# Output-projection input staging after the last attention pair: sample columns split in one batched pass, first prompt rows moved earlier, and the o_hi/o_lo counts renumbered

A Trainium2 kernel in raw Bass, reviewed for correctness before it was run.

## The reference

~~~python
import jax, jax.numpy as jnp
from jax import lax
import numpy as np
D_MODEL = 1024
BATCH = 1
SEQ = 1024
DEPTH = 2
DEC_BATCH = 8
DEC_SEQ = 1
PAST_LEN = 512
PAGE_SIZE = 128
N_A = DEPTH // 2
N_B = DEPTH - N_A
N_HEADS = 16
HEAD_DIM = D_MODEL // N_HEADS
CONV_W = 3
D_FF = -(-8 * D_MODEL // (3 * 256)) * 256
Q_BLOCK = 128
ALPHA = (2 * DEPTH) ** 0.25
BETA = (8 * DEPTH) ** -0.25
LN_EPS = 1e-5
ATTN_SCALE = HEAD_DIM ** -0.5
FORGET_BIAS = 3.0
kernel_name = "yoco_shortconv_fox_decoder_step"
def _layer_norm(x, g, b):
    xf = x.astype(jnp.float32)
    mu = jnp.mean(xf, axis=-1, keepdims=True)
    var = jnp.mean(jnp.square(xf - mu), axis=-1, keepdims=True)
    return ((xf - mu) * lax.rsqrt(var + LN_EPS) * g.astype(jnp.float32) + b.astype(jnp.float32)).astype(x.dtype)
def _swiglu(x, w_gu, w_down):
    g, u = jnp.split(x @ w_gu, 2, axis=-1)
    return (jax.nn.silu(g) * u) @ w_down
def _short_conv(x, hist, w_in, conv_w, w_out):
    T = x.shape[1]
    b_gate, c_gate, h = jnp.split(x @ w_in, 3, axis=-1)
    u = c_gate * h
    ext = jnp.concatenate([hist.astype(u.dtype), u], axis=1)
    z = conv_w[CONV_W - 1] * ext[:, CONV_W - 1:CONV_W - 1 + T]
    for j in range(CONV_W - 1):
        z = z + conv_w[j] * ext[:, j:j + T]
    y = (b_gate * z) @ w_out
    return y, ext[:, -(CONV_W - 1):]
def _shared_kv(x, kv_w, f_w, f_b):
    Bn, T, _ = x.shape
    k, v = jnp.split(x @ kv_w, 2, axis=-1)
    k = k.reshape(Bn, T, N_HEADS, HEAD_DIM)
    v = v.reshape(Bn, T, N_HEADS, HEAD_DIM)
    logf = jax.nn.log_sigmoid((x @ f_w + f_b).astype(jnp.float32))
    return k, v, logf
def _attend(q, k, v, cum_q, cum_kT, q_pos):
    s = jnp.einsum("bqhd,bkhd->bhqk", q, k).astype(jnp.float32) * ATTN_SCALE
    s = s + jnp.swapaxes(cum_q, 1, 2)[..., None] - cum_kT[:, :, None, :]
    k_pos = jnp.arange(k.shape[1])
    s = jnp.where(k_pos[None, :] <= q_pos[:, None], s, -jnp.inf)
    p = jax.nn.softmax(s, axis=-1).astype(v.dtype)
    return jnp.einsum("bhqk,bkhd->bqhd", p, v)
def _fox_prompt(x, q_w, o_w, k, v, cum):
    Bn, T, _ = x.shape
    nb = T // Q_BLOCK
    q = (x @ q_w).reshape(Bn, nb, Q_BLOCK, N_HEADS, HEAD_DIM).swapaxes(0, 1)
    cq = cum.reshape(Bn, nb, Q_BLOCK, N_HEADS).swapaxes(0, 1)
    cum_kT = jnp.swapaxes(cum, 1, 2)
    def block(args):
        qb, cqb, i = args
        return _attend(qb, k, v, cqb, cum_kT, i * Q_BLOCK + jnp.arange(Q_BLOCK))
    o = lax.map(block, (q, cq, jnp.arange(nb)))
    o = o.swapaxes(0, 1).reshape(Bn, T, D_MODEL)
    return o @ o_w
def _fox_sample(x, q_w, o_w, k_all, v_all, cum_all):
    Bn, T, _ = x.shape
    L = k_all.shape[1]
    q = (x @ q_w).reshape(Bn, T, N_HEADS, HEAD_DIM)
    o = _attend(q, k_all, v_all, cum_all[:, L - T:], jnp.swapaxes(cum_all, 1, 2), L - T + jnp.arange(T))
    return o.reshape(Bn, T, D_MODEL) @ o_w
def _trunk(x, conv_hist, past, a_w_in, a_conv_w, a_w_out, b_w_q, b_w_o, kv_w, f_w, f_b,
           ffn_w_gu, ffn_w_down, ln_g, ln_b):
    new_hist = []
    for l in range(DEPTH):
        if l < N_A:
            y, h = _short_conv(x, conv_hist[l], a_w_in[l], a_conv_w[l], a_w_out[l])
            new_hist.append(h)
        else:
            j = l - N_A
            if j == 0:
                k_new, v_new, logf_new = _shared_kv(x, kv_w, f_w, f_b)
                if past is None:
                    k_all, v_all, logf_all = k_new, v_new, logf_new
                else:
                    pk, pv, plf = past
                    k_all = jnp.concatenate([pk.astype(k_new.dtype), k_new], axis=1)
                    v_all = jnp.concatenate([pv.astype(v_new.dtype), v_new], axis=1)
                    logf_all = jnp.concatenate([plf.astype(jnp.float32), logf_new], axis=1)
                cum = lax.cumsum(logf_all, axis=1)
            if past is None:
                y = _fox_prompt(x, b_w_q[j], b_w_o[j], k_all, v_all, cum)
            else:
                y = _fox_sample(x, b_w_q[j], b_w_o[j], k_all, v_all, cum)
        x = _layer_norm(ALPHA * x + y, ln_g[l, 0], ln_b[l, 0])
        x = _layer_norm(ALPHA * x + _swiglu(x, ffn_w_gu[l], ffn_w_down[l]), ln_g[l, 1], ln_b[l, 1])
    return x, k_new, v_new, logf_new.astype(k_new.dtype), jnp.stack(new_hist)
def setup_inputs(seed: int = 0) -> dict:
    key = jax.random.key(seed)
    ks = jax.random.split(key, 20)
    n_pages = PAST_LEN // PAGE_SIZE
    n_used = DEC_BATCH * n_pages
    n_pool = (5 * n_used + 3) // 4
    def nrm(k, shape, s):
        return jax.random.normal(k, shape, jnp.float32) * s
    page_table = jax.random.permutation(ks[0], n_pool)[:n_used].reshape(DEC_BATCH, n_pages).astype(jnp.int32)
    d_inv = D_MODEL ** -0.5
    return {
        "x_prompt": nrm(ks[1], (BATCH, SEQ, D_MODEL), 1.0),
        "x_sample": nrm(ks[2], (DEC_BATCH, DEC_SEQ, D_MODEL), 1.0),
        "cache_k": nrm(ks[3], (n_pool, PAGE_SIZE, N_HEADS, HEAD_DIM), 1.0),
        "cache_v": nrm(ks[4], (n_pool, PAGE_SIZE, N_HEADS, HEAD_DIM), 1.0),
        "cache_logf": jax.nn.log_sigmoid(FORGET_BIAS + nrm(ks[5], (n_pool, PAGE_SIZE, N_HEADS), 1.0)),
        "state_conv": nrm(ks[6], (N_A, DEC_BATCH, CONV_W - 1, D_MODEL), 1.0),
        "page_table": page_table,
        "a_w_in": nrm(ks[7], (N_A, D_MODEL, 3 * D_MODEL), d_inv),
        "a_conv_w": nrm(ks[8], (N_A, CONV_W, D_MODEL), CONV_W ** -0.5),
        "a_w_out": nrm(ks[9], (N_A, D_MODEL, D_MODEL), BETA * d_inv),
        "b_w_q": nrm(ks[10], (N_B, D_MODEL, D_MODEL), d_inv),
        "b_w_o": nrm(ks[11], (N_B, D_MODEL, D_MODEL), BETA * d_inv),
        "kv_w": nrm(ks[12], (D_MODEL, 2 * D_MODEL), d_inv),
        "f_w": nrm(ks[13], (D_MODEL, N_HEADS), d_inv),
        "f_b": FORGET_BIAS + nrm(ks[14], (N_HEADS,), 0.1),
        "ffn_w_gu": nrm(ks[15], (DEPTH, D_MODEL, 2 * D_FF), d_inv),
        "ffn_w_down": nrm(ks[16], (DEPTH, D_FF, D_MODEL), BETA * D_FF ** -0.5),
        "ln_g": 1.0 + nrm(ks[17], (DEPTH, 2, D_MODEL), 0.02),
        "ln_b": nrm(ks[18], (DEPTH, 2, D_MODEL), 0.02),
    }
def reference(x_prompt, x_sample, cache_k, cache_v, cache_logf, state_conv, page_table,
              a_w_in, a_conv_w, a_w_out, b_w_q, b_w_o, kv_w, f_w, f_b,
              ffn_w_gu, ffn_w_down, ln_g, ln_b):
    hist0 = jnp.zeros((N_A, x_prompt.shape[0], CONV_W - 1, D_MODEL), x_prompt.dtype)
    y_prompt, k_prompt, v_prompt, logf_prompt, conv_prompt = _trunk(
        x_prompt, hist0, None, a_w_in, a_conv_w, a_w_out, b_w_q, b_w_o, kv_w, f_w, f_b,
        ffn_w_gu, ffn_w_down, ln_g, ln_b)
    db = x_sample.shape[0]
    past_k = cache_k[page_table].reshape(db, -1, N_HEADS, HEAD_DIM)
    past_v = cache_v[page_table].reshape(db, -1, N_HEADS, HEAD_DIM)
    past_lf = cache_logf[page_table].reshape(db, -1, N_HEADS)
    y_sample, k_sample, v_sample, logf_sample, conv_sample = _trunk(
        x_sample, state_conv, (past_k, past_v, past_lf), a_w_in, a_conv_w, a_w_out, b_w_q, b_w_o,
        kv_w, f_w, f_b, ffn_w_gu, ffn_w_down, ln_g, ln_b)
    return (y_prompt, y_sample, k_prompt, v_prompt, logf_prompt, conv_prompt,
            k_sample, v_sample, logf_sample, conv_sample)
_drawn_inputs = setup_inputs
def setup_inputs(seed=0):
    import zlib
    import numpy as np
    out = dict(_drawn_inputs(seed))
    spreads = {}
    factors = {'cache_logf': 3.489}
    for name, (base, spread) in spreads.items():
        noise = np.random.default_rng([zlib.crc32(name.encode()), seed]).standard_normal(out[name].shape)
        drawn = base * np.exp(spread * noise) if base else spread * noise
        out[name] = __import__('jax').numpy.asarray(drawn.astype(out[name].dtype))
    for name, factor in factors.items():
        out[name] = (out[name] * factor).astype(out[name].dtype)
    return out
~~~

## The kernel before

This version passed the check below.

Parts that the change does not touch are left out, as marked.

~~~python
from contextlib import ExitStack
import numpy as np
import concourse.bass as bass
from concourse import mybir
from concourse.alu_op_type import AluOpType as ALU
F32 = mybir.dt.float32
F32R = mybir.dt.float32r
BF16 = mybir.dt.bfloat16
I32 = mybir.dt.int32
ACT = mybir.ActivationFunctionType
AX = mybir.AxisListType.X
P = 128
D = 1024
KB = D // P
TP = 1024
NS = 8
T = TP + NS
NCH = 3
CH = T // NCH
TB = TP // P
H = 16
DH = 64
DFF = 2816
FB = DFF // P
FG = FB // 2
PAGE = 128
PPB = 4
NPAST = PAGE * PPB
DEPTH = 2
ALPHA = float((2 * DEPTH) ** 0.25)
EPS = 1e-5
QSCALE = DH ** -0.5
MASKED = 1e30
WR = 3
WCOLS = KB * P
TC = 86
NTC = T // TC
BPC = CH // TC
DBANKS = 4
YR = 4
SCOL = 256
VSUM = 384
HIST = 2
CONV_STEPS = 8
R_STATE, R_CONV, R_G, R_B = 0, NS * HIST, NS * HIST + 3, NS * HIST + 3 + 2 * DEPTH
NROWS = R_B + 2 * DEPTH
SLOTS = {"in": 0, "out": 6, "ffn0": 14, "f": 41, "kvq": 42, "o": 66, "ffn1": 74}
UNITS = {"in": 0, "out": 6, "ffn0": 14, "f": 18, "kvq": 19, "o": 43, "ffn1": 51}
STEPS = TB // 2
PAIR = 2 * STEPS
CUT = 5
# ... lines 52 to 59 left out
AFTER_PROJ = Pieces(range(CUT), range(CUT, KB))
AFTER_DOWN = Pieces((), range(KB))
LN_PIECES = (AFTER_PROJ, AFTER_DOWN) * DEPTH
LN_MEAN = ((3, 4, 5), (0, 7, 4)) * DEPTH
LN_VAR = ((6, 6, 6), (1, 7, 5)) * DEPTH
LN_BC = ((3, 4, 5), (2, 3, 6)) * DEPTH
VCOL = 400
LN_COUNTS = {"r": 0, "mean": NCH, "cent": NCH * KB, "q": NCH * KB, "s2": 2 * NCH, "dsum": 3 * NCH, "rsb": 0,
             "var": NCH, "sd": NCH, "rstd": 6 * NCH, "diag": NCH, "bc": NCH,
             "t": NCH * KB, "y": NCH * KB // 2, "hi": NCH * KB, "lo": NCH * KB // 2, "lod": NCH * KB // 2}
TAIL = (1, 4, 7)
TAIL_ORDER = (0, 2, 1, 3, 5, 4, 6, 7)
OBANK = (0, 4)
LAST = FG - 1
FFN_COUNTS = {"down": LAST * KB * NCH, "sum": LAST * KB * NCH, "res": KB}
HALF = T // 2
HC = HALF // 2
KH = KB // 2
WQ = KH * P
NP = 2 * LAST
MULTS = 7
BANK_A, BANK_C, BANK_E = (3, 4), (5, 6), (0, 1)
M_N1K1, M_N1K2, M_S2, M_S1, M_S3, M_N2K2, M_S4 = range(MULTS)
T_2, T_1, T_4, T_3 = range(4)
GATED = 8
FORMED = 12
PAIR_COUNTS = {"wsum": 4 * NP, "whigh": MULTS * NP, "wlow": MULTS * NP, "made": 2 * MULTS * NP, "saved": 6 * NP,
               "formed": (GATED + FORMED) * LAST, "gate": 4 * LAST, "tsum": 4, "phigh": 4 + FG, "plow": 4 + FG, "whole": 1}
ALONE = (0, KB - 1)
IN_BANKS = ((0, 1, 2), (2, 7, 3))
PART = (1, 2, 0)
IN_PAIRS = 3 * (KB // 2 - 1)
TURN_BANK = (3, 4, 5, 6, 7, 1, 2, 3, 4, 5, 6, 7, 3, 4, 5, 6, 7)
def turned_ahead(h):
    return max((j + 1 for j in range(h) if TURN_BANK[j] == TURN_BANK[h]), default=0)
IN_AT = [0]
for _h in range(2 * TB + 1):
    IN_AT.append(IN_AT[-1] + (3 if _h in (TB, TB + 1, 2 * TB) else 2))
LANDED = {"a": 0, "b": 1, "z0": 2, "z1": 3, "z2": 4, "zout": 5}
IN_COUNTS = {"wsum": 4 * IN_PAIRS, "whigh": MULTS * IN_PAIRS, "wlow": MULTS * IN_PAIRS, "made": 2 * MULTS * IN_PAIRS,
# ... lines 100 to 102 left out
LANDED_COUNTS = {"a": 32 * LAST, "b": 32 * LAST, "z0": 16 * 5, "z1": 16 * 5, "z2": 16, "zout": 16 * (FG + 1)}
# ... lines 104 to 128 left out
def build(nc, a):
    ctx = ExitStack()
    with ctx:
        def sem(name):
            return ctx.enter_context(nc.semaphore(name))
        base = (nc.sbuf_base + 31) // 32 * 32
        WIDE = KB * T * 4
        X_AT = base
        XH_AT = X_AT + WIDE
        XL_AT = XH_AT + WIDE
        ZH_AT = XL_AT + WIDE
        ZL_AT = ZH_AT + WIDE
        Z_END = ZL_AT + WIDE
        W_AT = Z_END + 3 * KB * 512
        M_AT = W_AT + 2 * WR * WCOLS * 4
        ROW = T * 4
# ... lines 145 to 154 left out
        xl = Area(XL_AT).put("xl", [P, KB, T], F32R)
        zh = Area(ZH_AT).put("zh", [P, KB, T], F32R)
        zl = Area(ZL_AT).put("zl", [P, KB, T], F32R)
        wa = Area(W_AT)
        whi = wa.put("whi", [P, WR, WCOLS], F32R)
# ... lines 160 to 176 left out
        credit_cells = ma.put("credit_cells", [P, 20], F32)
        osm = ma.put("osm", [P, KB, NS], F32)
        opast = ma.put("opast", [P, NS, KB], F32)
        onew = ma.put("onew", [P, KB, NS], F32)
# ... lines 181 to 213 left out
        ELO_AT = ZL_AT + 5 * ROW
# ... lines 215 to 276 left out
        PAGES_AT = ka.at
# ... lines 278 to 281 left out
        SC_AT = ka.at
# ... lines 283 to 302 left out
        OS = 4
        oa = Area(ZL_AT + 6 * ROW)
        oe = [oa.put(f"oe{e}", [P, TP], F32) for e in range(2)]
        ost = Area(XH_AT + OS * TP * 4).put("ost", [P, TP], F32)
        otmp = Area(ZL_AT + 6 * ROW - 2 * 2 * P * 4).put("otmp", [DH, 2, 2 * P], F32)
        assert oa.at <= Z_END
# ... lines 309 to 323 left out
        rbc = Area(SC_AT + PPB * NS * H * 4).put("rbc", [P, 2, 2 * P], F32)
        oraw = Area(XH_AT).put("oraw", [P, OS, TP], F32)
        ya = Area(ZH_AT + 2 * ROW)
        yrow = ya.put("yrow", [P, YR, D], F32)
        ps = ctx.enter_context(nc.psum_tensor("ps", [P, 8, 512], F32))
        q_t = nc.dram_tensor("q_t", [KB, 2, P, TP], F32, kind="Internal").ap()
        v_t = nc.dram_tensor("v_t", [KB, P, 2, TB * 2 * DH], F32, kind="Internal").ap()
        k_t = nc.dram_tensor("k_t", [KB, P, T], F32, kind="Internal").ap()
        o_t = nc.dram_tensor("o_t", [KB, P, TP], F32, kind="Internal").ap()
        ccum = nc.dram_tensor("ccum", [H, TP], F32, kind="Internal").ap()
        q_new = nc.dram_tensor("q_new", [NS, D], F32, kind="Internal").ap()
        bz_t = nc.dram_tensor("bz_t", [KB, P, T], F32, kind="Internal").ap()
        z_t = [nc.dram_tensor(f"z_t{l}", [FB, P, T], F32, kind="Internal").ap() for l in range(DEPTH)]
        credit_t = nc.dram_tensor("credit_t", [2, 4], F32, kind="Internal").ap()
# ... lines 338 to 400 left out
        sm = {k: sem(f"sm_{k}") for k in
              ("lgd", "prod", "sc", "qk", "qk2", "col", "tsc", "tlg", "sst", "slf", "soft", "exp", "pn",
               "pt", "pst", "pe", "mul", "o", "ofull", "osum", "done")}
        kp_in = [sem(f"kp_in{g}") for g in range(PPB)]
        qb_in = [sem(f"qb_in{j}") for j in range(2)]
        vp_in = [sem(f"vp_in{j}") for j in range(2)]
        o_in = [(landed[i], 16 + next((IN_COUNTS[k] + LANDED_COUNTS[k] for k, j in LANDED.items() if j == i), 0)) for i in range(KB - 1)]
        o_hi = sem("o_hi")
        o_lo = sem("o_lo")
        def apart(eng):
            eng.wait_ge(const_done, 1)
        block = ctx.enter_context(nc.Block())
        @block.sync
        def _(sp):
            def load(n, off, src, freed, dst=None):
                s = off % WR
                if freed is not None:
                    done, count = freed
                    count = count if isinstance(count, int) else sp.to_reg(count)
                    apart(sp)
                    sp.wait_ge(done, count)
                dst = wraw[:, s, :] if dst is None else dst
                sp.dma_start(dst.rearrange("p (k n) -> p k n", k=KB), src).then_inc(w_loaded[s], 16)
            def first_weights(j):
                load(j, j, w_in[:, :, (1, 2, 0)[j] * D:(1, 2, 0)[j] * D + P], None)
# ... lines 426 to 471 left out
            def load_ffn(l):
# ... lines 473 to 476 left out
                def gate_up(n, f, q, freed):
                    load(n, n, gu[:, :, f * P + q * DFF:(f + 1) * P + q * DFF], freed)
                def after(done, count):
                    count = count if isinstance(count, int) else sp.to_reg(count)
                    apart(sp)
                    sp.wait_ge(done, count)
                def pair(i, q):
                    for m in range(2):
                        sp.dma_start(pair_w[q]["load"][m].rearrange("p (k n) -> p k n", k=KB),
                                     gu[:, :, bass.ds((2 * i + 2 + m) * P + q * DFF, P)]).then_inc(p["ab"[q]], 16)
                def store_z(grp, src):
                    sp.dma_start(z_t[l][bass.ds(2 * grp, 2), :, :].rearrange("f p t -> p f t"), src[:, :, :]).then_inc(p["zout"], 16)
                def load_z(grp):
                    k = 2 if grp == FG - 3 else grp % 2
# ... lines 491 to 557 left out
            def load_kvq(it, m, keys):
# ... lines 559 to 566 left out
                if m == 0:
                    src = w_kv[:, :, bass.ds(it * P + D, P)]
                elif keys:
                    src = w_kv[:, :, bass.ds((2 * it + m - 1 - KB) * P, P)]
                else:
                    src = w_q[:, :, bass.ds((2 * it + m - 1) * P, P)]
                load(n0 + 3 * it + m, n0 + m, src, freed, dst)
            def load_sample(it, j):
                for g in range(PPB):
# ... lines 576 to 596 left out
            load_sample(KB - 1, 1)
            def load_q(b, e, q, done):
                for half in range(2):
                    sp.dma_start(f32(q[half * DH:(half + 1) * DH, :]),
                                 q_t[bass.ds(b, 1), half, e * DH:(e + 1) * DH, :].rearrange("a p t -> (a p) t")).then_inc(done, 16)
            def load_k(b, e, k, done):
                ksrc = k_t[bass.ds(b, 1), e * DH:(e + 1) * DH, 0:TP].rearrange("a p t -> (a p) t")
                for half in range(2):
                    sp.dma_start(k[half * DH:(half + 1) * DH, :], ksrc).then_inc(done, 16)
            def load_cum(b, e, cum, done):
                sp.dma_start(cum[:, :], ccum[bass.ds(2 * b + e, 1), :].to_broadcast([P, TP])).then_inc(done, 16)
            def load_qk(b, e):
                load_q(b, e, qa[e], qk_in[e])
# ... lines 610 to 686 left out
            for m in range(KB - 1):
                if m >= OS:
                    sp.wait_ge(o_lo, m - OS + 1)
                sp.dma_start(oraw[:, m % OS, :], o_t[m]).then_inc(o_in[m][0], 16)
            for m in range(WR, KB):
                load(SLOTS["o"] + m, SLOTS["o"] + m, w_o[:, :, m * P:(m + 1) * P], used(UNITS["o"] + m))
# ... lines 693 to 1017 left out
        def _(act):
# ... lines 1019 to 1101 left out
            def z_again(n, a0, a1):
                act.wait_ge(*ip.at("made", 2 * MULTS * IN_PAIRS))
                act.wait_ge(*ip.at(f"z{n}", 16))
                act.activation(zh[:, a0:a1, :], izraw[:, a0:a1, :], ACT.Copy).then_inc(ip["phigh"], 1)
            for c in range(NCH):
                conv_copy(0, c)
# ... lines 1108 to 1117 left out
            act.wait_ge(bz_done, 4 * (IN_PAIRS // 3))
            act.activation(zh[:, 5:7, :], zout[:, :, :], ACT.Copy).then_inc(ip["phigh"], 1)
            conv_copy(1, 0)
            z_again(0, 0, 2)
# ... lines 1122 to 1128 left out
            for c in range(NCH):
                act.wait_ge(bz_done, 4 * (IN_PAIRS // 3) + c + 1)
                act.activation(sl(zh[:, ALONE[1], :], c), sl(bz, c), ACT.Copy).then_inc(z_hi, 1)
            high(n + 2, n + 2, (full[2], NCH + 3))
            def ln_squares(i, c, a=0, b=KB):
# ... lines 1134 to 1177 left out
            def ffn_act(l):
# ... lines 1179 to 1258 left out
                def z_high(grp):
                    k = 2 if grp == FG - 3 else grp % 2
                    act.wait_ge(*p.at(f"z{k}", 16 if k == 2 else 16 * ((5 if grp == FG - 1 else grp // 2 + 1))))
                    dst = xh[:, 6:8, :] if k == 2 else zh[:, 2 * k:2 * k + 2, :]
                    act.activation(dst, zraw[k][:, :, :], ACT.Copy).then_inc(p["phigh"], 1)
                def down_pair(grp):
# ... lines 1265 to 1356 left out
            def forget():
# ... lines 1358 to 1362 left out
                act.activation(fl[:, :], fw1[:, :], ACT.Ln).then_inc(kv["fa"], 1)
            def take(g, dst, col, m, scale, done):
                for c in range(NCH):
                    act.wait_ge(full[c], g + 1)
                    act.activation(sl(dst, c), ps[:, c, 0:CH], ACT.Copy, scale=scale).then_inc(free[c], 1)
                act.wait_ge(free[NCH - 1], g + 1)
                act.activation(scol[:, col, bass.ds(m, 1), :].rearrange("p a t -> p (a t)"), dst[:, TP:T], ACT.Copy).then_inc(done, 1)
            def by_token(dst, bank, turned, copied, n):
                for half in range(2):
# ... lines 1372 to 1460 left out
                act.wait_ge(at["tfull"], groups(PAIR) * b + tg + 1)
                act.activation(pth[st % 2][:, 4 * P * g:4 * P * g + turned(st, g)],
                               ps[:, 4 + tg % 2, 0:turned(st, g)], ACT.Copy).then_inc(at["pthi"], 1)
            def r_copy(b, st):
                s = PAIR * b + st
                act.wait_ge(at["rfull"], s + 1)
                act.wait_ge(at["odone"], s + 1)
                act.activation(rbc[:, st % 2, :], ps[:, 6 + st % 2, 2 * P:4 * P], ACT.Copy).then_inc(at["rcopy"], 1)
            def o_half(st):
                e, j = st // STEPS, st % STEPS
                if st >= 2:
                    act.wait_ge(at["osum"], st - 1)
                act.wait_ge(at["odone"], 2 + PAIR * (KB - 1) + st + 1)
                act.activation(otmp[:, st % 2, :], oe[e][DH:P, j * 2 * P:(j + 1) * 2 * P], ACT.Copy).then_inc(at["ohalf"], 1)
            def step(b, st, last=False):
                for g in range(STEPS):
                    if g < width(st):
                        pt_high(b, st, g)
                    if g == 0 and st >= 1:
                        r_copy(b, st - 1)
                    if g < 2 and not (last and st + 2 >= PAIR):
                        exps(b, st + 2, g)
                if last and st >= 2:
                    o_half(st - 2)
            for t in range(2):
                exps(0, 0, t)
            act.wait_ge(sm["soft"], 4)
            act.activation(sst[:, :], sst[:, :], ACT.Exp, bias=sml[:, 1:2], accum_out=sml[:, 2:3]).then_inc(sm["exp"], 1)
            for t in range(2):
                exps(0, 1, t)
            act.wait_ge(kv["vtdma"], 16 * KB)
            for j in range(2):
                act.wait_ge(kv[f"k{j}dma"], 16 * (KB // 2))
            step(0, 0)
            act.wait_ge(sm["pt"], 1)
            act.activation(pst[:, :, :].rearrange("p a q -> p (a q)"), ps[:, 6, :], ACT.Copy).then_inc(sm["pst"], 1)
            step(0, 1)
            for m in range(WR):
                high(SLOTS["o"] + m, SLOTS["o"] + m, None)
            with act.Fori(0, KB - 1) as b:
                for st in range(2, PAIR + 2):
                    step(b, st)
            for st in range(2, PAIR):
                step(KB - 1, st, True)
            r_copy(KB - 1, PAIR - 1)
            o_half(PAIR - 2)
            act.wait_ge(sm["done"], 1)
            def o_high(m, src):
                act.activation(zh[:, m, 0:TP], src, ACT.Copy).then_inc(o_hi, 1)
                act.activation(zh[:, m, TP:T], osm[:, m, :], ACT.Copy).then_inc(o_hi, 1)
            for m in range(3):
                act.wait_ge(o_in[m][0], o_in[m][1] + 16)
                o_high(m, oraw[:, m % OS, :])
            o_half(PAIR - 1)
            for m in range(3, KB - 1):
                act.wait_ge(o_in[m][0], o_in[m][1] + 16)
                o_high(m, oraw[:, m % OS, :])
            act.wait_ge(at["osum"], PAIR)
            o_high(KB - 1, ost[:, :])
            proj("o", 2)
            ffn_act(1)
            down_high(1, 3)
            def out_rows(i):
                rows = P if i < TB else NS
                if i >= YR:
                    act.wait_ge(y_st[i % YR], 16 * (i // YR))
                act.wait_ge(orow_t, 2 * i + 2)
                act.activation(yrow[0:rows, i % YR, 512:D], ps[0:rows, OBANK[i % 2] + 1, :], ACT.Copy).then_inc(orow_a, 1)
            ln_squares(3, 2)
            ln_out(3, 1, 0, 4)
            ln_root(3, 2)
            ln_out(3, 1, 4, 8)
            out_rows(0)
            out_rows(1)
            s = ln[3]
            act.wait_ge(*s.at("bc", NCH))
            act.activation(ln_r[:, :], ps[:, s.bc[2], 0:CH], ACT.Copy).then_inc(s["rsb"], 1)
            g, bb = R_G + 3, R_B + 3
            j = 2 * KB
            for m in TAIL_ORDER:
                if m in TAIL:
                    k = TAIL.index(m)
                    act.wait_ge(*s.at("hi", k + 1))
                    act.activation(sl(x32[:, m, :], 2), ln_t[:, 3 + k, :], ACT.Identity,
                                   bias=vec[:, m, bb:bb + 1], scale=vec[:, m, g:g + 1]).then_inc(s["lo"], 1)
                else:
                    act.wait_ge(*s.at("t", j + 1))
                    act.activation(sl(x32[:, m, :], 2), ln_t[:, j % 3, :], ACT.Identity,
                                   bias=vec[:, m, bb:bb + 1], scale=vec[:, m, g:g + 1]).then_inc(s["y"], 1)
                    j += 1
            for i in range(2, TB + 1):
                out_rows(i)
        @block.vector
        def _(dve):
            for n, (s, credit) in enumerate(((ffn[0]["sum"], DBANKS), (ffn[0]["down"], 1), (prs[0]["formed"], FORMED), (prs[0]["saved"], 2), (at["ptlo"], 2), (at["odone"], 2),
                                             (kv["vt"], 2), (kv["vtok"], 2), (kv["vl"], 2),
                                             (kv["kt"], 4), (kv["ktok"], 2), (sm["sc"], PPB), (sm["o"], 2))):
                dve.memset(credit_cells[:, n:n + 1], 0.0).then_inc(s, credit)
            for i in range(TB):
                for half in range(2):
# ... lines 1561 to 1579 left out
            def conv_rows(b):
# ... lines 1581 to 1595 left out
                dve.tensor_copy(csave[:, m, HIST:HIST + NS], ubuf[:, HIST + TP:HIST + T]).then_inc(conv, 1)
            def gated(b, c, done):
                dve.wait_ge(full[c], NCH * b + 3)
                dve.tensor_tensor(sl(bz, c), sl(zbuf, c), ps[:, IN_BANKS[b][c], 0:CH], ALU.mult).then_inc(done, 1)
            def conv_low(c):
                dve.wait_ge(z_hi, c + 1)
                dve.tensor_tensor(sl(zl[:, ALONE[1], :], c), sl(bz, c), f32(sl(zh[:, ALONE[1], :], c)), ALU.subtract).then_inc(free[c], 1)
            def in_t_sum(k, a, b, op):
                dve.tensor_tensor(itraw[k][:, :, :], a[:, :, :], b[:, :, :], op).then_inc(ip["tsum"], 1)
# ... lines 1605 to 1624 left out
            def in_bank(banks):
                return lambda h: ps[:, banks[h], 0:HC]
            def in_product(u, k, done):
                n, t = ((0, 0), (1, 1), (1, 0), (0, 1))[k]
                dve.wait_ge(*ip.at("formed", 8 * u + (2, 4, 6, 8)[k]))
                part = slice(t * HALF, (t + 1) * HALF)
                dve.tensor_tensor(zout[:, n, part], zout[:, n, part], gates[:, n, part], ALU.mult).then_inc(done, 1)
            def conv_pair(i, n):
                m, first = 2 * i + 1 + n, CONV_STEPS + 8 * i + 4 * (1 - n)
# ... lines 1634 to 1643 left out
            def in_pair(u):
# ... lines 1645 to 1661 left out
                in_form(u, dst, 1, 1, M_S3, lambda h: u3_c[:, h, :], in_bank(BANK_E))
                done = (None, in_u, bz_done)[kind]
                if done is not None:
                    in_product(u, 0, done)
                in_form(u, dst, 1, 0, M_N2K2, lambda h: u3_c[:, h, :], in_bank(BANK_C))
                if done is not None:
                    in_product(u, 1, done)
                in_form(u, dst, 0, 1, M_S4, lambda h: u2_c[:, h, :], in_bank(BANK_E))
                if done is not None:
                    in_product(u, 2, done)
                    in_product(u, 3, done)
            def z_again_low(n, raw, a0, a1):
                dve.wait_ge(*ip.at("phigh", 4 + n))
                dve.tensor_tensor(zl[:, a0:a1, :], raw, f32(zh[:, a0:a1, :]), ALU.subtract).then_inc(ip["plow"], 1)
            dve.wait_ge(in_hi, IN_AT[2 * TB + 1])
            in_t_sum(T_1, quad[0][1], quad[0][0], ALU.subtract)
# ... lines 1678 to 1849 left out
            def ffn_dve(l, i):
# ... lines 1851 to 1863 left out
                def z_low(grp):
                    k = 2 if grp == FG - 3 else grp % 2
                    hi, lo = (xh[:, 6:8, :], xl[:, 6:8, :]) if k == 2 else (zh[:, 2 * k:2 * k + 2, :], zl[:, 2 * k:2 * k + 2, :])
                    dve.wait_ge(*p.at("phigh", 4 + grp + 1))
                    dve.tensor_tensor(lo, zraw[k][:, :, :], f32(hi), ALU.subtract).then_inc(p["plow"], 1)
# ... lines 1869 to 2198 left out
            def pt_low(b, st, g):
                tg = groups(st) + g
                dve.wait_ge(at["pthi"], groups(PAIR) * b + tg + 1)
                dve.tensor_tensor(ptl[st % 2][:, 4 * P * g:4 * P * g + turned(st, g)],
                                  ps[:, 4 + tg % 2, 0:turned(st, g)],
                                  f32(pth[st % 2][:, 4 * P * g:4 * P * g + turned(st, g)]),
                                  ALU.subtract).then_inc(at["ptlo"], 1)
            def o_scale(b, st):
                s = PAIR * b + st
                e, j = st // STEPS, st % STEPS
                spread = dve.to_reg(s + 1) if not isinstance(s, int) else s + 1
                summed = dve.to_reg(s + 1) if not isinstance(s, int) else s + 1
                stored_before = dve.to_reg(16 * (b + 1)) if not isinstance(b, int) else 16 * (b + 1)
                apart(dve)
                if j == 0:
                    dve.wait_ge(oe_add[e], stored_before)
                dve.wait_ge(at["ofull"], summed)
                dve.wait_ge(at["rcopy"], spread)
                dve.tensor_tensor(oe[e][:, j * 2 * P:(j + 1) * 2 * P], ps[:, 6 + st % 2, 0:2 * P], rbc[:, st % 2, :],
                                  ALU.mult).then_inc(at["odone"], 1)
            def step(b, st, last=False):
                for g in range(STEPS):
                    if g < width(st):
                        pt_low(b, st, g)
                    if g == 0 and st >= 2:
                        o_scale(b, st - 2)
                    if g in (1, 2) and not (last and st + 3 >= PAIR):
                        maxima(b, st + 3, g - 1)
                if not (last and st + 2 >= PAIR):
                    inverse(b, st + 2)
            def sample_sum(b):
                summed = dve.to_reg(b + 1) if not isinstance(b, int) else b + 1
                apart(dve)
                dve.wait_ge(sm["ofull"], summed)
                dve.tensor_copy(opast[:, bass.ds(b, 1), :].rearrange("p a k -> p (a k)"),
                                ps[:, 1, VSUM:VSUM + KB]).then_inc(sm["osum"], 1)
            inverse(0, 1)
            step(0, 0)
            dve.wait_ge(sm["pe"], 1)
            dve.tensor_tensor(onew[:, :, :].rearrange("p k b -> p (k b)"), ps[:, 7, SCOL:SCOL + KB * NS],
                              scol[:, 0, :, :].rearrange("p k b -> p (k b)"), ALU.mult).then_inc(sm["osum"], 1)
            step(0, 1)
            with dve.Fori(0, KB - 1) as b:
                for st in range(2, PAIR + 2):
                    step(b, st)
                sample_sum(b)
            for st in range(2, PAIR):
                step(KB - 1, st, True)
            o_scale(KB - 1, PAIR - 2)
            sample_sum(KB - 1)
            dve.wait_ge(sm["osum"], NS + 1)
            dve.tensor_tensor(osm[:, :, :], opast[:, :, :].rearrange("p b k -> p k b"), onew[:, :, :], ALU.add).then_inc(sm["done"], 1)
            def o_low(m, src):
                dve.wait_ge(o_hi, 2 * m + 2)
                dve.tensor_tensor(zl[:, m, TP:T], osm[:, m, :], f32(zh[:, m, TP:T]), ALU.subtract)
                dve.tensor_tensor(zl[:, m, 0:TP], src, f32(zh[:, m, 0:TP]), ALU.subtract).then_inc(o_lo, 1)
            for m in range(3):
                o_low(m, oraw[:, m % OS, :])
            o_scale(KB - 1, PAIR - 1)
            for m in range(3, KB - 1):
                if m == 5:
                    dve.wait_ge(at["osum"], PAIR)
                o_low(m, oraw[:, m % OS, :])
            o_low(KB - 1, ost[:, :])
            proj("o", 2, False)
            ffn_dve(1, 3)
            def out_rows(i):
                rows = P if i < TB else NS
                if i >= YR:
                    dve.wait_ge(y_st[i % YR], 16 * (i // YR))
                dve.wait_ge(orow_t, 2 * i + 1)
                dve.tensor_copy(yrow[0:rows, i % YR, 0:512], ps[0:rows, OBANK[i % 2], :]).then_inc(orow_d, 1)
            ln_scale(3, 1, range(0, 4))
            ln_spread(3, 2)
            ln_eps(3, 2)
            ln_scale(3, 1, range(4, 8))
            ln_rstd(3, 2)
            out_rows(0)
            out_rows(1)
            ln_scale(3, 2, [m for m in range(KB) if m not in TAIL])
            for i in range(2, TB + 1):
                out_rows(i)
        @block.tensor
        def _(pe):
            def passes(out, w_h, w_l, m_h, m_l, start, stop, onto=False):
                pe.matmul(out, w_h, m_h, start=start, stop=False, skip_group_check=onto)
                pe.matmul(out, w_h, m_l, start=False, stop=False, skip_group_check=onto)
                return pe.matmul(out, w_l, m_h, start=False, stop=stop, skip_group_check=onto)
            def triple(n, g, mh, ml, after, ready=None, weights=None):
                if weights is None:
                    weights = [(whi[:, (n + u) % WR, :], wlo[:, (n + u) % WR, :], P) for u in range(NCH)]
                for c in range(NCH):
                    for u in range(NCH):
                        wh, wl, cols = weights[u]
                        if c == 0:
                            pe.wait_ge(w_hi, n + u + 1)
                            pe.wait_ge(w_lo, n + u + 1)
                        pe.wait_ge(free[u], g + c)
                        for k in range(KB):
                            if ready is not None and u == 0:
                                ready(c, k)
                            mm = passes(ps[0:cols, u, 0:CH], wh[:, k * cols:(k + 1) * cols], wl[:, k * cols:(k + 1) * cols],
                                        sl(mh[:, k, :], c), sl(ml[:, k, :], c), k == 0, k == KB - 1)
                            if k < KB - 1:
                                for what in after.get((c, u, k), ()):
# ... lines 2304 to 2451 left out
            pe.wait_ge(*ip.at("plow", 8))
            unit(SLOTS["out"], SLOTS["out"], UNITS["out"], zh, zl)
            for half in range(2):
                for k in range(4):
                    mm = pe.transpose(ps[0:HIST + NS, 3 + half, k * P:(k + 1) * P], csave[:, 4 * half + k, :], ident[:, :])
                mm.then_inc(crow_t, 1)
            for m in range(1, CUT):
                unit(SLOTS["out"] + m, SLOTS["out"] + m, UNITS["out"] + m, zh, zl)
            triple(SLOTS["out"] + CUT, UNITS["out"] + CUT, zh, zl, ln_first_part(0))
            def ffn_pe(l):
                st = f"ffn{l}"
# ... lines 2463 to 2526 left out
                def down_piece(grp, m, c, j):
                    pe.wait_ge(*s.at("sum", grp * KB * NCH + j + 1))
                    for d in range(2):
# ... lines 2530 to 2535 left out
                        else:
                            mh, ml = zh[:, 2 * (grp % 2) + d, :], zl[:, 2 * (grp % 2) + d, :]
                        mm = passes(ps[:, 3 + j % DBANKS, 0:CH], wh[:, m * P:(m + 1) * P], wl[:, m * P:(m + 1) * P],
                                    sl(mh, c), sl(ml, c), d == 0, d == 1)
                    mm.then_inc(s["down"], 1)
                def last_down():
# ... lines 2542 to 2547 left out
                    for c in range(NCH):
                        for m in range(KB):
                            j = c * KB + m
                            pe.wait_ge(*s.at("sum", (LAST - 1) * KB * NCH + j + 1))
                            for b, (wh, wl, slot) in enumerate(blocks):
# ... lines 2553 to 2557 left out
                                mm = passes(ps[:, 3 + j % DBANKS, 0:CH], wh[:, m * P:(m + 1) * P], wl[:, m * P:(m + 1) * P],
                                            sl(zh[:, slot, :], c), sl(zl[:, slot, :], c), b == 0, b == 3)
                            mm.then_inc(s["down"], 1)
                            for what in hooks.get(j, ()):
# ... lines 2562 to 2575 left out
            triple(SLOTS["f"], UNITS["f"], xh, xl,
                   {(0, 0): [lambda: ln_var(1, 1), lambda: ln_mean(1, 2)], (0, 1): [lambda: ln_bc(1, 1)],
                    (1, 0): [lambda: ln_var(1, 2)], (1, 1, 3): [lambda: ln_bc(1, 2)]},
                   ready_f, [(fhi, flo, H), (ehi[2], elo[2], P), (whi[:, 0, :], wlo[:, 0, :], P)])
            def transposes(src, bank, done):
                for half in range(2):
                    for i in range(4):
                        mm = pe.transpose(ps[:, bank + half, i * P:(i + 1) * P],
                                          src[:, (4 * half + i) * P:(4 * half + i + 1) * P], ident[:, :])
                    mm.then_inc(done, 1)
            def sample_rows(j, bank):
                for half in range(2):
# ... lines 2588 to 2726 left out
                n = width(st - 1)
                for g in range(STEPS):
                    if g < width(st):
                        turn(b, st, g)
                    if g == 0 and st >= 1:
                        inverse_rows(b, st - 1)
                    if g < 2 and not (last and st + 3 >= PAIR):
                        scores(b, st + 3, g)
                        if g == 0 and st == PAIR + 1:
                            sample_sum(b)
                    if g >= 1 and st >= 1:
                        for k in range(n * (g - 1) // 3, n * g // 3):
                            values(b, st - 1, k)
            pe.wait_ge(sm["slf"], 1)
            pe.wait_ge(kv["rowv"], 1)
            for st in range(3):
                for t in range(2):
                    scores(0, st, t)
            pe.wait_ge(kv["ktok"], 2 * KB + 2)
            pe.wait_ge(kv["rowk"], 1)
            step(0, 0)
            sample_weights()
            pe.wait_ge(sm["pst"], 1)
            step(0, 1)
            pe.wait_ge(sm["osum"], 1)
            with pe.Fori(0, KB - 1) as b:
                for st in range(2, PAIR + 2):
                    step(b, st)
            for st in range(2, PAIR):
                step(KB - 1, st, True)
            inverse_rows(KB - 1, PAIR - 1)
            for g in range(STEPS):
                values(KB - 1, PAIR - 1, g)
            pe.wait_ge(at["sdr"], 2 * PAIR * KB)
            sample_sum(KB - 1)
            def first_o(g):
                n = SLOTS["o"]
                s = n % WR
                pe.wait_ge(w_hi, n + 1)
                pe.wait_ge(w_lo, n + 1)
                for last in range(2):
                    for c in range(NCH):
                        if not last:
                            pe.wait_ge(free[c], g)
                        for k in range(KB - 1, KB) if last else range(KB - 1):
                            if c == 0:
                                pe.wait_ge(o_lo, k + 1)
                            mm = passes(ps[:, c, 0:CH], whi[:, s, k * P:(k + 1) * P], wlo[:, s, k * P:(k + 1) * P],
                                        sl(zh[:, k, :], c), sl(zl[:, k, :], c), k == 0, k == KB - 1)
                        if last:
                            mm.then_inc(full[c], 1)
            first_o(UNITS["o"])
            for m in range(1, CUT):
                unit(SLOTS["o"] + m, SLOTS["o"] + m, UNITS["o"] + m, zh, zl)
            triple(SLOTS["o"] + CUT, UNITS["o"] + CUT, zh, zl, ln_first_part(2))
            ffn_pe(1)
            def out_rows(i):
                rows = P if i < TB else NS
                for half in range(2):
                    c = (i * P + rows - 1) // CH
                    if c < 2:
                        pe.wait_ge(*ln[3].at("y", KB * (c + 1)))
                    else:
                        pe.wait_ge(*ln[3].at("y", NCH * KB - len(TAIL)))
                        pe.wait_ge(*ln[3].at("lo", len(TAIL)))
                    if i >= 2:
                        pe.wait_ge((orow_d, orow_a)[half], i - 1)
                    for k in range(4):
                        mm = pe.transpose(ps[0:rows, OBANK[i % 2] + half, k * P:(k + 1) * P],
                                          x32[:, 4 * half + k, i * P:i * P + rows], ident[:, :])
                    mm.then_inc(orow_t, 1)
            ln_var(3, 1)
            ln_mean(3, 2)
            ln_bc(3, 1)
            pe.wait_ge(*ffn[1].at("sum", DBANKS + LAST * KB * NCH))
            out_rows(0)
            ln_var(3, 2)
            pe.wait_ge(*ln[3].at("rstd", 6 * 2 + 1))
            out_rows(1)
            ln_bc(3, 2)
            for i in range(2, TB + 1):
                out_rows(i)
def first_head(b, st):
    return isinstance(b, int) and b == 0 and st < STEPS
def width(st):
    return st % STEPS + 1
def groups(st):
    return sum(width(i) for i in range(st))
def span(st, t):
    return P * (2 * (st % STEPS) + t + 1)
def turned(st, g):
    return P * (3 if g == st % STEPS else 4)
_INS = ["x_prompt", "x_sample", "cache_k", "cache_v", "cache_logf", "state_conv", "page_table", "a_w_in", "a_conv_w",
        "a_w_out", "b_w_q", "b_w_o", "kv_w", "f_w", "f_b", "ffn_w_gu", "ffn_w_down", "ln_g", "ln_b"]
_OUTS = [("y_prompt", (1, TP, D)), ("y_sample", (NS, 1, D)), ("k_prompt", (1, TP, H, DH)), ("v_prompt", (1, TP, H, DH)),
         ("logf_prompt", (1, TP, H)), ("conv_prompt", (1, 1, HIST, D)), ("k_sample", (NS, 1, H, DH)),
         ("v_sample", (NS, 1, H, DH)), ("logf_sample", (NS, 1, H)), ("conv_sample", (1, NS, HIST, D))]
def kernel(**inputs):
    import numpy as _np
    import concourse.bacc as _bacc
    from concourse import mybir as _mybir
    from concourse.bass_utils import run_bass_kernel_spmd as _run
    nc = _bacc.Bacc("TRN2", target_bir_lowering=False, num_devices=1)
    arrays, args = {}, {}
    for name in _INS:
        arr = _np.ascontiguousarray(inputs[name])
        arrays[name] = arr
        args[name] = nc.dram_tensor(name, arr.shape, _mybir.dt.from_np(arr.dtype), kind="ExternalInput").ap()
    for name, shape in _OUTS:
        args[name] = nc.dram_tensor(name, shape, F32, kind="ExternalOutput").ap()
    build(nc, args)
    r = _run(nc, [arrays], core_ids=[0])
    return tuple(r.results[0][name] for name, _ in _OUTS)
~~~

## The change

The change shortens the hand-off from attention to the output projection. The eight small per-row copies and subtractions of the sample columns become one ACT copy and one DVE subtraction over all `KB` rows. Prompt rows 0–2 no longer wait for `sm["done"]`, so their high and low parts start while the last attention step is still finishing. A helper `o_count` gives the new semaphore value for each row, and the PE waits use it.

~~~diff
--- before.py
+++ after.py
@@ -1503,16 +1503,17 @@
             for st in range(2, PAIR):
                 step(KB - 1, st, True)
             r_copy(KB - 1, PAIR - 1)
             o_half(PAIR - 2)
-            act.wait_ge(sm["done"], 1)
             def o_high(m, src):
                 act.activation(zh[:, m, 0:TP], src, ACT.Copy).then_inc(o_hi, 1)
-                act.activation(zh[:, m, TP:T], osm[:, m, :], ACT.Copy).then_inc(o_hi, 1)
             for m in range(3):
+                if m == 2:
+                    o_half(PAIR - 1)
                 act.wait_ge(o_in[m][0], o_in[m][1] + 16)
                 o_high(m, oraw[:, m % OS, :])
-            o_half(PAIR - 1)
+            act.wait_ge(sm["done"], 1)
+            act.activation(zh[:, :, TP:T], osm[:, :, :], ACT.Copy).then_inc(o_hi, 1)
             for m in range(3, KB - 1):
                 act.wait_ge(o_in[m][0], o_in[m][1] + 16)
                 o_high(m, oraw[:, m % OS, :])
             act.wait_ge(at["osum"], PAIR)
@@ -2244,18 +2245,20 @@
                 sample_sum(b)
             for st in range(2, PAIR):
                 step(KB - 1, st, True)
             o_scale(KB - 1, PAIR - 2)
+            def o_low(m, src):
+                dve.wait_ge(o_hi, o_count(m))
+                dve.tensor_tensor(zl[:, m, 0:TP], src, f32(zh[:, m, 0:TP]), ALU.subtract).then_inc(o_lo, 1)
+            o_low(0, oraw[:, 0, :])
+            o_scale(KB - 1, PAIR - 1)
+            o_low(1, oraw[:, 1, :])
             sample_sum(KB - 1)
             dve.wait_ge(sm["osum"], NS + 1)
             dve.tensor_tensor(osm[:, :, :], opast[:, :, :].rearrange("p b k -> p k b"), onew[:, :, :], ALU.add).then_inc(sm["done"], 1)
-            def o_low(m, src):
-                dve.wait_ge(o_hi, 2 * m + 2)
-                dve.tensor_tensor(zl[:, m, TP:T], osm[:, m, :], f32(zh[:, m, TP:T]), ALU.subtract)
-                dve.tensor_tensor(zl[:, m, 0:TP], src, f32(zh[:, m, 0:TP]), ALU.subtract).then_inc(o_lo, 1)
-            for m in range(3):
-                o_low(m, oraw[:, m % OS, :])
-            o_scale(KB - 1, PAIR - 1)
+            o_low(2, oraw[:, 2, :])
+            dve.wait_ge(o_hi, 4)
+            dve.tensor_tensor(zl[:, :, TP:T], osm[:, :, :], f32(zh[:, :, TP:T]), ALU.subtract).then_inc(o_lo, 1)
             for m in range(3, KB - 1):
                 if m == 5:
                     dve.wait_ge(at["osum"], PAIR)
                 o_low(m, oraw[:, m % OS, :])
@@ -2769,9 +2772,9 @@
                         if not last:
                             pe.wait_ge(free[c], g)
                         for k in range(KB - 1, KB) if last else range(KB - 1):
                             if c == 0:
-                                pe.wait_ge(o_lo, k + 1)
+                                pe.wait_ge(o_lo, o_count(k))
                             mm = passes(ps[:, c, 0:CH], whi[:, s, k * P:(k + 1) * P], wlo[:, s, k * P:(k + 1) * P],
                                         sl(zh[:, k, :], c), sl(zl[:, k, :], c), k == 0, k == KB - 1)
                         if last:
                             mm.then_inc(full[c], 1)
@@ -2805,8 +2808,10 @@
             out_rows(1)
             ln_bc(3, 2)
             for i in range(2, TB + 1):
                 out_rows(i)
+def o_count(m):
+    return m + 1 if m < 3 else m + 2
 def first_head(b, st):
     return isinstance(b, int) and b == 0 and st < STEPS
 def width(st):
     return st % STEPS + 1
~~~

## The check

The check is the build for the chip, then a run in the instruction-level simulator with its race detector on. The run must end, and the outputs must be finite and agree with the reference within bounds. The ways it can end:

A. it passes
B. a data race: two accesses to the same memory (SBUF, PSUM or DRAM) that nothing orders, a PSUM bank conflict among them
C. a semaphore race: a wait that different increments can meet, or an increment or clear that is not ordered with a wait and can change what the wait sees
D. deadlock or hang: instructions wait on each other for ever, whether the build finds the cycle, the simulator stops, or the run times out
E. NaN or inf turns up in an output or on the way
F. wrong values: finite, but they differ from the reference by more than the check allows
G. a read of memory that was never written or still holds another tile's data, or an access out of bounds
H. the build refuses the kernel: no space, an operand or instruction that the hardware rules do not allow, or a check of the builder such as low-precision accumulation
I. the chip stops the program with an error

## The review, before the run

**Counts.** ACT now raises `o_hi` to 1, 2, 3 for rows 0–2, to 4 for the sample columns, to 5–8 for rows 3–6 and to 9 for row 7. `o_count` gives 1, 2, 3, 5, 6, 7, 8, 9, which matches. DVE raises `o_lo` in the same order: rows 0, 1, 2, sample columns, rows 3–7. SP waits `o_lo >= m - OS + 1`, which is 1, 2, 3 for m = 4, 5, 6. Those are still rows 0–2, so reuse of the `oraw` slots is safe. Each semaphore has one incrementing engine in the code shown.

**Sample columns against PE.** Columns 1024–1031 are read only in chunk c = 2 (688–1031). The c = 0 loop of `first_o` has already waited for `o_lo >= 8`, which covers the sample increment at 4. Safe.

**Deadlock.**
- `o_low(0)` needs `o_hi` 1 and `o_low(1)` needs 2. ACT raises both before `o_half(PAIR - 1)`.
- That `o_half` needs DVE's `o_scale(KB - 1, PAIR - 1)`, which sits between `o_low(0)` and `o_low(1)`.
- ACT then waits `sm["done"]`, which DVE raises before `o_low(2)`.
- No cycle shows. An SP wait in the omitted lines could add one, but the old DVE order already put rows 0–2 before the last `o_scale`.

**PSUM.** `first_o` may now start in bank 0 while DVE's `sample_sum` still reads bank 1 at `VSUM`. PE reaches bank 1 only after `o_lo >= 8`, which follows that read. The last `o_scale` reads bank 7. Safe.

**SBUF aliasing, the place of least trust.** The new `dve.tensor_tensor(zl[:, :, TP:T], ...)` writes all eight rows at once, before the loop that contains `if m == 5: dve.wait_ge(at["osum"], PAIR)`. At least two attention buffers lie inside `zl`.
- `ROW` is 4128 bytes. `oe` starts at `ZL_AT + 6 * ROW`. `oe[0]` covers `zl[:, 6, 0:1024]`, and `oe[1][:, 0:8]` is exactly `zl[:, 6, TP:T]`. That slice is consumed by step 4 (osum 5). `o_half(7)` waits for osum 6 before ACT goes on to `o_hi` 3 and 4, so row 6 is ordered. `oe[1]` ends 32 bytes before `zl[:, 7, TP:T]`, so row 7 is free.
- `otmp` covers bytes 22720–24767 of `zl`. `zl[:, 5, TP:T]` is bytes 24736–24767. On partitions 0–63 that is `otmp[:, 1, 248:256]`.

`o_half(PAIR - 1)` writes `otmp[:, 1, :]` (7 % 2 = 1). A further engine, whose code is omitted, adds it into `ost` and raises `at["osum"]` to 8. Both ACT and DVE wait on that semaphore, and neither raises it in the code shown; GpSimd is the likely adder.

The new DVE write waits only for `o_hi >= 4`. That proves ACT finished writing `otmp`, not that the adder finished reading it. The last osum value ACT has waited for by then is 6; its wait for `PAIR` comes after row 6. `sm["done"]` depends on the sample path and says nothing about `at["osum"]` reaching 8. The read of `otmp[:, 1, 248:256]` and the write of `zl[0:64, 5, 1024:1032]` are therefore unordered. In the old code row 5's sample columns were written inside `o_low(5)`, behind the osum wait. The Trainium skill's "The Big Picture" page says engines synchronise only through semaphores, and none links this pair.

In time the add probably finishes first, because a 1024-column ACT copy lies between. The values would then most likely be right, and the race detector would be what objects.

**Second doubt.** Rows 0 and 1 of `zh` and row 0 of `zl` are now written without `sm["done"]`, which used to place them after PE's last `values` through `sm["ofull"]`. ACT has only seen `rfull` for the last step, and PE issues that step's `values` afterwards. If `pth`, `ptl` or the value tiles lie in those rows, that is another race. The layout is omitted, so this stays open.

**Numerics and shapes.** `osm` and the `TP:T` slices are both [P, KB, NS]. The arithmetic per element is unchanged, and `osm` is complete before either use.

Chances: A 9, B 84, C 1, D 3, E 0, F 2, G 1, H 0, I 0.

Forecast: B.

## The result

The version failed with a data race.

~~~text
RaceCondition: Single-core race (core 0)
WRITE(zl_53) without proper synchronization with prior op READ(otmp_220) which is Pool instruction #516, but this WRITE is only synchronized with Pool instructions through #514.
Prior Instruction I-2664 :  PL TensorTensor wait:S[at_ohalf]>=8 out=[dt.float32@ost_219_set+66304:[[1024, 64], [1, 256]]] in=[dt.float32@oe1_218_set+768:[[1024, 64], [1, 256]], dt.float32@otmp_220_set+256:[[512, 64], [1, 256]]] op=AluOpType.add  update:S[at_osum]++1
Current Instruction I-8413 : DVE TensorTensor wait:S[o_hi]>=4 out=[dt.float32r@zl_53_set+1024:[[8256, 128], [1032, 8], [1, 8]]] in=[dt.float32@osm_72_set:[[64, 128], [1, 64]], dt.float32@zh_52_set+1024:[[8256, 128], [1032, 8], [1, 8]]] op=AluOpType.subtract  update:S[o_lo]++1
~~~

## The repair

A later version passed the same check. Against the failing version:

~~~diff
--- before.py
+++ after.py
@@ -2251,22 +2251,23 @@
                 dve.tensor_tensor(zl[:, m, 0:TP], src, f32(zh[:, m, 0:TP]), ALU.subtract).then_inc(o_lo, 1)
             o_low(0, oraw[:, 0, :])
             o_scale(KB - 1, PAIR - 1)
             o_low(1, oraw[:, 1, :])
             sample_sum(KB - 1)
             dve.wait_ge(sm["osum"], NS + 1)
             dve.tensor_tensor(osm[:, :, :], opast[:, :, :].rearrange("p b k -> p k b"), onew[:, :, :], ALU.add).then_inc(sm["done"], 1)
             o_low(2, oraw[:, 2, :])
             dve.wait_ge(o_hi, 4)
-            dve.tensor_tensor(zl[:, :, TP:T], osm[:, :, :], f32(zh[:, :, TP:T]), ALU.subtract).then_inc(o_lo, 1)
+            dve.tensor_tensor(zl[:, 0:5, TP:T], osm[:, 0:5, :], f32(zh[:, 0:5, TP:T]), ALU.subtract).then_inc(o_lo, 1)
             for m in range(3, KB - 1):
                 if m == 5:
                     dve.wait_ge(at["osum"], PAIR)
+                    dve.tensor_tensor(zl[:, 5:KB, TP:T], osm[:, 5:KB, :], f32(zh[:, 5:KB, TP:T]), ALU.subtract)
                 o_low(m, oraw[:, m % OS, :])
             o_low(KB - 1, ost[:, :])
             proj("o", 2, False)
             ffn_dve(1, 3)
             def out_rows(i):
                 rows = P if i < TB else NS
                 if i >= YR:
                     dve.wait_ge(y_st[i % YR], 16 * (i // YR))
                 dve.wait_ge(orow_t, 2 * i + 1)
~~~

## Which parts matter

Each of these was run through the same check:

- only the part of the repair at lines 2260 to 2260 (from `dve.tensor_tensor(zl[:, :, TP:T], osm[:, :, :], f32(zh[:, :, TP:T]), A`) of the failing version: read memory that it had not written, or went out of bounds ("RuntimeError: Attempt to read data for sbuf tensor zl_53 (id: 10) accessed memory that's potentially conflicting with /   - otmp_220 (line 150, ")
- only the part of the repair at lines 2264 to 2264 (from `o_low(m, oraw[:, m % OS, :])`) of the failing version: failed with a data race, as before

## Why

The fault is one line: `dve.tensor_tensor(zl[:, :, TP:T], osm[:, :, :], f32(zh[:, :, TP:T]), ALU.subtract).then_inc(o_lo, 1)`. It writes the sample columns of all eight rows of `zl` at once. Row 5's share lies over a buffer that another engine may still be reading.

**Addresses.** `ROW = T * 4` is 4128 bytes.
- `otmp` starts at `ZL_AT + 6 * ROW - 2 * 2 * P * 4`. That is byte 22720 of `zl`, and it ends at 24768 on 64 partitions. Its half `otmp[:, 1, :]` is bytes 23744 to 24767.
- `zl[:, 5, TP:T]` is bytes 24736 to 24767. On partitions 0–63 that is `otmp[:, 1, 248:256]`.

**The message.** The prior read is at `otmp_220_set+256`, which is half 1. It also reads `oe1_218_set+768`, and 768 = 3 × 256 gives e = 1, j = 3, so this is step 7 of the last pair. Its `wait:S[at_ohalf]>=8` agrees. The current write starts at `zl_53_set+1024` with eight rows of eight, which is the batched write.

**Order of events.**
1. ACT's `o_half(PAIR - 1)` waits for `at["osum"]` to reach 6, writes `otmp[:, 1, :]` and raises `at["ohalf"]` to 8.
2. Pool's step-7 add may then start. It raises `at["osum"]` to 8 when it ends.
3. ACT does not wait for that. It splits row 2, waits for `sm["done"]`, splits the sample columns and raises `o_hi` to 4.
4. DVE passes `dve.wait_ge(o_hi, 4)` and writes.

Through ACT, DVE knows only that `at["osum"]` reached 6, which is the add of step 5. The message says DVE is synchronised with Pool through #514 while the read is #516. That fits one add per step, although Pool's code is not printed. `sm["done"]` is raised by DVE itself and adds nothing about this add.

The old code wrote row 5's sample columns inside `o_low(5)`, after `dve.wait_ge(at["osum"], PAIR)`. Batching lifted them above that wait.

**The repair.** It has two parts, and the part runs show that both are needed.
- Line 2260 narrows the early write to rows 0–4. Row 4 ends at byte 20640, below `otmp`. Alone, this part leaves rows 5–7 of the sample columns unwritten, and the run stopped on a read of `zl_53` that conflicts with `otmp_220`.
- Line 2264 adds the write of rows 5–7 after the wait for `at["osum"]` to reach 8. Alone, it failed with a data race as before, because the early write still covered row 5.

Together they cure the fault. The write now follows the increment that the step-7 add itself makes. The new write carries no increment, so the `o_lo` numbers stay as they were. DVE's next instruction, `o_low(5)`, raises `o_lo` to 7. PE reads the sample columns in chunk 2, after it has waited for 8. The version before used the same pattern of an uncounted write ahead of a counted one.

The repair leaves `o_count`, the earlier `o_half(PAIR - 1)`, the dropped `sm["done"]` wait for prompt rows 0–2 and ACT's batched copy unchanged, and the version passes with them.

**Not settled.** By the addresses and counts printed, only row 5 needed to move. Row 6's sample columns are `oe[1][:, 0:8]`, last read in step 4 (by ACT's copy on partitions 64–127 and by the add), and row 7's lie 32 bytes past the end of `oe[1]`. A repair that moves row 5 alone was not run. The message names one race, so the failing run alone does not exclude others. The repaired version passed the check, so none was reported in the lines it keeps.

## On a chip

Yes, it could: the Trainium skill's overview page ("The Big Picture") says that engines run in parallel and that unsynchronised access to the same memory is a real hazard. By the operands in the tool message, a late Pool add would put wrong values into `ost` columns 1016–1023 on partitions 64–127, so the harm would be wrong prompt outputs rather than a stop. A full ACT row copy and a DVE row subtraction lie in between, so the add would probably finish first; no chip run is shown.

## The review in hindsight

The review was right about the letter, the line and the byte range. The step that decided it was turning `Area` offsets into bytes and laying each row's sample columns against `otmp` and `oe`, instead of treating `zl` as one free buffer. That gave `otmp[:, 1, 248:256]`, which is the overlap behind the tool's two instructions.

The second step was asking what `o_hi >= 4` proves. The review stated that it "proves ACT finished writing `otmp`, not that the adder finished reading it", and counted that ACT had waited for `at["osum"]` only up to 6. Its inference that the unseen adder was GpSimd is confirmed by the Pool instruction in the message.

It also cleared rows 6 and 7 by address and count, which fits the message, whose racing read is `otmp`; the repair moves both rows as well, so no run tests that clearance.

The second doubt, rows 0 and 1 of `zh` and row 0 of `zl` written without `sm["done"]`, did not come true. The repaired version keeps those early writes and passes. The review left it open because the layout was not printed, which was fair.

## What to carry to other kernels

When per-row operations are merged into one, the merged operation must wait for everything that any of its rows still needs to wait for. Look for a guard inside the old loop, such as `if m == 5:`, and check which rows the merge lifts above it. Work out in bytes what shares memory with each row. An increment attached to the instruction that wrote a scratch buffer shows that the write is done, not that its readers are; trace the wait back to each reader's completion, directly or through an engine that has waited for it.
